# A change to a kernel

A Trainium2 kernel in Tile. Each change is traced through the code before it is run; then its result is given, and at the end why.

## The inputs

From the reference program:

~~~python
D_MODEL = 1024
BATCH = 1
SEQ = 256
DEPTH = 1
GRID_W = 64
CTX_LEN = 256
D_MIX = D_MODEL
GROUP_W = D_MIX // 4
HY_W = GROUP_W
SC_W = GROUP_W
GLA_HEADS = 4
GLA_DV = GROUP_W // GLA_HEADS
GLA_DK = GLA_DV // 2
GLA_QK = GLA_HEADS * GLA_DK
GLA_V = GLA_HEADS * GLA_DV
GLA_RANK = 16
GLA_TAU = 16.0
GDN_HEADS = 4
GDN_DK = GROUP_W // GDN_HEADS
GDN_DV = GDN_DK
GDN_KW = GDN_HEADS * GDN_DK
GDN_VW = GDN_HEADS * GDN_DV
HY_EMB = 33
HY_HID = 64
HY_DECAY_TARGET = 1e-2
HY_FAST_PCT = 0.3
HY_SLOW_PCT = 1.5
CHUNK = 64
N_EXPERTS = 32
TOP_K = 4
D_EXPERT = D_MODEL
SWIGLU_LIMIT = 7.0
SWIGLU_ALPHA = 1.702
LN_EPS = 1e-5
RMS_EPS = 1e-6
L2_EPS = 1e-6
DN_ALPHA = (2 * DEPTH) ** 0.25
DN_BETA = (8 * DEPTH) ** -0.25
HY_COLS = 3 * HY_W
SC_COLS = 3 * SC_W
GLA_COLS = 2 * GLA_QK + 2 * GLA_V + 2 * GLA_RANK
GDN_COLS = 2 * GDN_KW + 2 * GDN_VW + 4 * GDN_HEADS
D_IN = HY_COLS + SC_COLS + GLA_COLS + GDN_COLS
kernel_name = 'hybrid_hyena_conv_gla_gdn_moe_diffusion_trunk'
~~~

The reference program's inputs, by name, type and shape:

~~~text
x: float32 [1, 256, 1024]
c: float32 [1, 1024]
ctx: float32 [1, 256, 1024]
c_ctx: float32 [1024]
w_ada: float32 [1, 1024, 6144]
b_ada: float32 [1, 6144]
w_in: float32 [1, 1024, 3376]
hy_conv_w: float32 [1, 3, 768]
hy_conv_b: float32 [1, 768]
hy_w1: float32 [1, 33, 64]
hy_b1: float32 [1, 64]
hy_w2: float32 [1, 64, 64]
hy_b2: float32 [1, 64]
hy_w3: float32 [1, 64, 64]
hy_b3: float32 [1, 64]
hy_w4: float32 [1, 64, 512]
hy_freq: float32 [1, 3, 64]
hy_d: float32 [1, 256]
sc_conv_w: float32 [1, 3, 256]
gla_w_a: float32 [1, 2, 16, 128]
gla_b_a: float32 [1, 2, 128]
gla_norm_w: float32 [1, 64]
gdn_conv_w: float32 [1, 3, 768]
gdn_a_log: float32 [1, 2, 4]
gdn_dt_bias: float32 [1, 2, 4]
gdn_norm_w: float32 [1, 64]
w_out: float32 [1, 1024, 1024]
ln1_g: float32 [1, 1024]
ln1_b: float32 [1, 1024]
w_router: float32 [1, 1024, 32]
b_router: float32 [1, 32]
w_gate: float32 [1, 32, 1024, 1024]
b_gate: float32 [1, 32, 1024]
w_up: float32 [1, 32, 1024, 1024]
b_up: float32 [1, 32, 1024]
w_down: float32 [1, 32, 1024, 1024]
b_down: float32 [1, 32, 1024]
ln2_g: float32 [1, 1024]
ln2_b: float32 [1, 1024]
~~~

## The kernel

This version passes the check below. Parts that the changes do not touch are left out, as marked.

~~~python
import math
from contextlib import ExitStack
import numpy as np
import concourse.bass as bass
import concourse.tile as tile
from concourse import mybir
from concourse._compat import with_exitstack
F32 = mybir.dt.float32
F32R = mybir.dt.float32r
F16 = mybir.dt.float16
I32 = mybir.dt.int32
U8 = mybir.dt.uint8
AF = mybir.ActivationFunctionType
OP = mybir.AluOpType
AX = mybir.AxisListType
PSUM = bass.MemoryType.PSUM
ET = mybir.EngineType
T = 256
D = 1024
NE = 32
# ... lines 21 to 26 left out
def pack(d):
    off, o, parts = {}, 0, []
# ... lines 29 to 33 left out
def shape_constants():
# ... lines 35 to 40 left out
    gt = (loc[:, None] > loc[None, :]) & same
# ... lines 42 to 48 left out
    sel = np.stack([np.repeat((half == p)[:, None], 64, 1) for p in range(2)], 1).reshape(128, 128)
# ... lines 50 to 72 left out
    for l in range(6):
        b = 1 << l
        pair = (i[:, None] // (2 * b)) == (i[None] // (2 * b))
        up = pair & (i[:, None] % (2 * b) < b) & (i[None] % (2 * b) >= b)
# ... lines 77 to 88 left out
    def fold(x):
        return x.reshape(2, 128, 256).transpose(1, 0, 2)
# ... lines 91 to 103 left out
    dft = np.concatenate([fold(x).reshape(128, -1) for x in (c, s, c.T / 256.0, -s.T / 256.0)], 1)
    return cons, off, cons2, off2, masks, np.ascontiguousarray(flt.astype(np.float32)), np.ascontiguousarray(dft.astype(np.float32))
CONS, COFF, CONS2, COFF2, MASKS, FLT, DFT = shape_constants()
def layouts(inp):
# ... lines 108 to 122 left out
    def conv(w):
        return w.reshape(3, -1, 128).transpose(2, 1, 0).reshape(128, -1)
# ... lines 125 to 131 left out
    vb = {
        'gconv': conv(g['gdn_conv_w'][0]), 'hconv': conv(g['hy_conv_w'][0]), 'hcb': cols(g['hy_conv_b'][0]),
        'sconv': conv(g['sc_conv_w'][0]), 'hyd': cols(g['hy_d'][0]),
# ... lines 135 to 138 left out
    vc = {
        'ln2g': cols(g['ln2_g'][0]), 'ln2b': cols(g['ln2_b'][0]),
        'br': np.broadcast_to(g['b_router'][0][None], (128, 32)),
        'wr': g['w_router'][0].reshape(8, 128, 32).transpose(1, 0, 2).reshape(128, 256),
# ... lines 143 to 146 left out
    B, ob = pack(vb)
    Cc, oc = pack(vc)
    xt = np.stack([g['x'][0].T.reshape(8, 128, T), g['ctx'][0].T.reshape(8, 128, T)], 2)
    arr = {
        'xT': np.ascontiguousarray(xt.transpose(1, 0, 2, 3).reshape(128, 8, 2 * T)),
        'x': np.ascontiguousarray(g['x'][0]),
        'va': A, 'vb': B, 'vc': Cc, 'cons': CONS, 'cons2': CONS2, 'masks': MASKS, 'flt': FLT, 'dft': DFT,
        'rows': np.ascontiguousarray(np.stack([g['ln1_g'][0], g['ln1_b'][0]], 0).reshape(1, 2 * D)),
        'w_ada': g['w_ada'][0], 'w_in': g['w_in'][0], 'w_out': g['w_out'][0],
        'w_gate': g['w_gate'][0], 'w_up': g['w_up'][0], 'w_down': g['w_down'][0], 'b_down': g['b_down'][0],
# ... lines 157 to 159 left out
def trunk(ctx: ExitStack, tc: tile.TileContext, I, out, offs, dbg=None, nexp=NE):
    nc = tc.nc
    V, S_, P_, G_ = nc.vector, nc.scalar, nc.tensor, nc.gpsimd
    oa, ob, oc = offs
    def dump(name, ap):
        if dbg and name in dbg:
            nc.sync.dma_start(dbg[name], ap)
    def width(o):
        return sum(n for _, n in o.values())
    cst = ctx.enter_context(tc.tile_pool(name="cst", bufs=1))
    ringa = ctx.enter_context(tc.tile_pool(name="ringa", bufs=1))
# ... lines 171 to 178 stand in the diff
    def t512(name, dt=F32):
        return tp.tile([128, 512], dt, tag="f2", name=name)
    def t256(name):
        return tp.tile([128, 256], F32, tag="f1", name=name)
    def small(name, n=32):
# ... lines 184 to 195 stand in the diff
    nva = width(oa)
    va, flt = early[:, 0:nva], early[:, nva:nva + 2304]
    load(va, I['va'])
    xT = I['xT'].rearrange("p (g k) t -> g p k t", g=2)
    xus = []
    for i, tag in enumerate(("kvT", "kw")):
        x = fp.tile([128, 4, 512], F32, tag=tag, name=f"xu{i}")
        load(x, xT[i])
        xus.append(x)
    load(flt, I['flt'])
    def A(k):
        o, n = oa[k]
        return va[:, o:o + n]
# ... lines 209 to 217 stand in the diff
    S_.activation(sT, A('c'), AF.Silu)
    mod = cst.tile([128, 6, 8, 2], F32, name="mod")
    bada = cst.tile([128, 48], F32, name="bada")
    V.tensor_copy(bada, A('b_ada'))
    def ada(sec, nv):
        us = load_ada(sec)
# ... lines 224 to 230 stand in the diff
        if sec in (1, 4):
            V.tensor_single_scalar(mod[:, sec, :, 0:nv], mod[:, sec, :, 0:nv], 1.0, op=OP.add)
    ada(0, 2)
    ada(1, 2)
    vb = fp.tile([128, width(ob)], F32, name="vb")
    load(vb, I['vb'])
    cons2 = cst.tile(list(I['cons2'].shape), F32, name="cons2")
    load(cons2, I['cons2'])
    cons = fp.tile(list(I['cons'].shape), F32, name="cons")
    masks = fp.tile(list(I["masks"].shape), U8, name="masks")
# ... lines 241 to 244 left out
    def Cv(k):
        o, n = oc[k]
        return vc[:, o:o + n]
    def C(k):
        if k in COFF2:
            o, n = COFF2[k]
            return cons2[:, o:o + n]
        o, n = COFF[k]
        return cons[:, o:o + n]
    ident = C('ident')
    identr = cst.tile([128, 128], F32R, name="identr")
    V.tensor_copy(identr, ident)
# ... lines 257 to 262 left out
    def sine(dst, ps, lyr):
        a = t256(f"sna{lyr}")[0:64]
        V.tensor_scalar(a, ps[0:64, 0:256], A('hb')[0:64, lyr:lyr + 1], A('hf')[0:64, lyr:lyr + 1], op0=OP.add, op1=OP.mult)
        n = t256(f"snn{lyr}")[0:64]
# ... lines 267 to 271 left out
        S_.activation(dst, a, AF.Sin)
    hid = flt[0:33, 2048:2304]
    for lyr, (wn, kk) in enumerate((('hw1', 33), ('hw2', 64), ('hw3', 64))):
        ps = bank(f"pshy{lyr}")
        P_.matmul(ps[0:64, 0:256], A(wn)[0:kk, :], hid, start=True, stop=True)
        h = t256(f"hid{lyr}")[0:64]
# ... lines 278 to 281 left out
        ps = bank(f"pshk{t}")
# ... lines 283 to 286 left out
    for t in range(2):
        ab = t512(f"habs{t}")
        S_.activation(ab, kfb[:, t], AF.Abs)
        P_.matmul(psl, C('ones'), ab, start=(t == 0), stop=(t == 1))
    l1 = t256("l1")
# ... lines 292 to 295 left out
    G_.tensor_tensor(ks[:, :, 0:256], kfb[:, :, 0:256], kfb[:, :, 256:512], op=OP.add)
    G_.tensor_tensor(ks[:, :, 256:512], kfb[:, :, 256:512], kfb[:, :, 0:256], op=OP.subtract)
    kre = fp.tile([128, 2, 256], F32, tag="kre", name="kre")
    kim = fp.tile([128, 2, 256], F32, tag="kim", name="kim")
    for i, (mat, kdst) in enumerate(((fC, kre), (fS, kim))):
        ps = bank(f"psK{i}")
        for m in range(2):
            for t in range(2):
                P_.matmul(ps[:, m * 256:(m + 1) * 256], mat[:, t, m * 128:(m + 1) * 128], ks[:, t, i * 256:(i + 1) * 256],
                          start=(m == 0 and t == 0), stop=(t == 1), skip_group_check=True)
        V.tensor_tensor(kdst, ps.rearrange("p (m c) -> p m c", m=2), l1.unsqueeze(1).to_broadcast([128, 2, 256]), op=OP.mult)
    xhs = [fp.tile([128, 4, 512], F32R, tag=f"p8{c}", name=f"xh{c}") for c in "ab"]
    xls = [fp.tile([128, 4, 512], F32R, tag=f"p8{c}", name=f"xl{c}") for c in "cd"]
    xh = [xhs[k // 4][:, k % 4] for k in range(8)]
    xl = [xls[k // 4][:, k % 4] for k in range(8)]
    for k in range(8):
        x = xus[k // 4][:, k % 4]
        for s in range(2):
            sl = slice(s * T, (s + 1) * T)
            V.tensor_scalar(x[:, sl], x[:, sl], mod[:, 1, k, s:s + 1], mod[:, 0, k, s:s + 1], op0=OP.mult, op1=OP.add)
        S_.activation(xh[k], x, AF.Copy)
        V.tensor_sub(xl[k], x, xh[k])
# ... lines 318 to 329 stand in the diff
        V.tensor_sub(hl_[:, 1, 0:n], src, hl_[:, 0, 0:n])
        return hl_[:, 0], hl_[:, 1]
    def mm3(ps, ah, al, bh, bl, start, stop):
        P_.matmul(ps, ah, bh, start=start, stop=False, skip_group_check=True)
        P_.matmul(ps, al, bh, start=False, stop=False, skip_group_check=True)
        P_.matmul(ps, ah, bl, start=False, stop=stop, skip_group_check=True)
    def proj_cols(name, u, nch, ntok):
        per = 512 // ntok
# ... lines 338 to 344 stand in the diff
        return dst
# ... lines 346 to 352 stand in the diff
        return dst
    def conv3(dst, src, w, ctx_too, bias=None):
        if bias is None:
            S_.activation(dst, src, AF.Copy, scale=w[:, 1:2])
        else:
            S_.activation(dst, src, AF.Identity, scale=w[:, 1:2], bias=bias)
        regs = [(slice(0, T), 4)] + ([(slice(T, 2 * T), 1)] if ctx_too else [])
        for sl, r in regs:
            d = dst[:, sl].rearrange("p (r t) -> p r t", r=r)
# ... lines 362 to 365 left out
    def rsqrt(dst, src, n, name, mul, eps, post=1.0):
        xe, y, u = small(f"rsx{name}", n), small(f"rsy{name}", n), small(f"rsu{name}", n)
        V.tensor_scalar(xe, src, mul, eps, op0=OP.mult, op1=OP.add)
        S_.activation(y, xe, AF.Ln)
        S_.activation(y, y, AF.Exp, scale=-0.5)
        V.tensor_tensor(u, xe, y, op=OP.mult)
        V.tensor_tensor(u, u, y, op=OP.mult)
        V.tensor_scalar(u, u, -0.5 * post, 1.5 * post, op0=OP.mult, op1=OP.add)
        V.tensor_tensor(dst, y, u, op=OP.mult)
    uA = load_in("uA", [(GDN0 + 256, GDN0 + 768)])
    uB = load_in("uB", [(GLA0 + 128, GLA0 + 512), (GLA0 + 768, GLA0 + 800), (GDN0 + 1024, GDN0 + 1040)])
    load(cons, I['cons'])
    mst = fp.tile(list(I["masks"].shape), I32, tag="hy", name="mst")
    load(mst, I['masks'])
    G_.tensor_copy(masks, mst)
    load(vc, I['vc'])
# ... lines 382 to 385 left out
    for c, ps in enumerate(dA):
        conv3(kvT[:, c], ps, gw[:, 2 + c], True)
        S_.activation(kvT[:, c], kvT[:, c], AF.Silu)
    dB = proj_toks("B", uB, 432, range(4))
    kvs = fp.tile([128, 4, 432], F32, name="kvs")
    for t, ps in enumerate(dB):
        S_.activation(kvs[:, t], ps[:, 0:432], AF.Copy)
    dump('kvs', kvs)
    dC_ = proj_cols("C", uC, 3, 256)
# ... lines 395 to 399 left out
    S_.activation(glq, dC_[2], AF.Copy, scale=32.0 ** -0.5)
    uD = load_in("uD", [(GLA0 + 512, GLA0 + 768), (GDN0 + 768, GDN0 + 1024)])
    dD = proj_toks("D", uD, 512, range(2))
    zr = fp.tile([128, 2, 512], F32, name="zr")
    for t, ps in enumerate(dD):
        S_.activation(zr[:, t], ps, AF.Silu)
    G_.tensor_tensor(zr, zr, Bv('nw').unsqueeze(1).to_broadcast([128, 2, 512]), op=OP.mult)
    yT = yp.tile([128, 8, 256], F32, tag="yT", name="yT")
    uE = load_in("uE", [(SC0, SC0 + 512)])
# ... lines 409 to 415 stand in the diff
    dE = proj_cols("E", uE, 4, 256)
    bgs = fp.tile([128, 4, 256], F32, tag="e4a", name="bgs")
    for c in range(4):
        S_.activation(bgs[:, c], dE[c], AF.Copy)
    dF = proj_cols("F", uF, 4, 256)
    for c in range(2):
        u = t256(f"scu{c}")
        V.tensor_tensor(u, dF[c], bgs[:, 2 + c], op=OP.mult)
        w = t256(f"scw{c}")
        conv3(w, u, sw[:, c], False)
        G_.tensor_tensor(yT[:, 2 + c], w, bgs[:, c], op=OP.mult)
# ... lines 427 to 433 left out
    G_.tensor_tensor(zT, hyu[:, 2:4], hyu[:, 4:6], op=OP.mult)
    ps = bank("pszt")
    for t in range(2):
        for c in range(2):
            P_.transpose(ps[:, t * 256 + c * 128:t * 256 + (c + 1) * 128], zT[:, c, t * 128:(t + 1) * 128], ident)
    S_.activation(zk, ps.rearrange("p (t c) -> p t c", t=2), AF.Copy)
    zf = []
    for i, mat in enumerate((dC, dS)):
        ps = bank(f"psZf{i}")
        for m in range(2):
            for t in range(2):
                P_.matmul(ps[:, m * 256:(m + 1) * 256], mat[:, t, m * 128:(m + 1) * 128], zk[:, t], start=(m == 0 and t == 0), stop=(t == 1), skip_group_check=True)
        zf.append(ps.rearrange("p (m c) -> p m c", m=2))
    def m2(name):
        return t512(name).rearrange("p (m c) -> p m c", m=2)
    yre, ta = m2("yre"), m2("ta")
    V.tensor_tensor(yre, zf[0], kre, op=OP.mult)
    V.tensor_tensor(ta, zf[1], kim, op=OP.mult)
    V.tensor_tensor(yre, yre, ta, op=OP.add)
    yim, tb = m2("yim"), m2("tb")
    V.tensor_tensor(yim, zf[0], kim, op=OP.mult)
    V.tensor_tensor(tb, zf[1], kre, op=OP.mult)
    V.tensor_tensor(yim, yim, tb, op=OP.subtract)
    ps = bank("psyh")
    for c in range(2):
        for m in range(2):
            P_.matmul(ps[:, c * 256:(c + 1) * 256], yre[:, m, c * 128:(c + 1) * 128], dCi[:, m], start=(c == 0 and m == 0), stop=False, skip_group_check=True)
            P_.matmul(ps[:, c * 256:(c + 1) * 256], yim[:, m, c * 128:(c + 1) * 128], dSi[:, m], start=False, stop=(m == 1), skip_group_check=True)
    for c in range(2):
        ya = t256(f"ya{c}")
        V.scalar_tensor_tensor(ya, zT[:, c], Bv('hyd')[:, c:c + 1], ps[:, c * 256:(c + 1) * 256], op0=OP.mult, op1=OP.add)
        G_.tensor_tensor(yT[:, c], ya, hyu[:, c], op=OP.mult)
# ... lines 466 to 471 left out
        for dst, o in ((ga, 416), (gb, 424)):
# ... lines 473 to 475 left out
    S_.activation(t0, t0, AF.Exp, scale=-1.0)
    S_.activation(t0, t0, AF.Ln, bias=1.0)
    V.scalar_tensor_tensor(t0, ga, 0.0, t0, op0=OP.max, op1=OP.add)
    S_.activation(t1, Bv('al'), AF.Exp)
    V.scalar_tensor_tensor(g, t0, -1.0, t1, op0=OP.mult, op1=OP.mult)
    S_.activation(beta, gb, AF.Exp, scale=-1.0)
    V.tensor_single_scalar(beta, beta, 1.0, op=OP.add)
# ... lines 483 to 499 left out
    V.tensor_tensor(bec, nbeta, ecum, op=OP.mult)
# ... lines 501 to 509 left out
        V.tensor_reduce(ss, p8(sq), axis=AX.X, op=OP.add)
        rsqrt(rk, ss, 8, name, 1.0, L2_EPS, post)
        V.tensor_tensor(flat8(dst), p8(ps), rk.unsqueeze(2).to_broadcast([128, 8, 64]), op=OP.mult)
# ... lines 513 to 522 left out
    ps = bank("pstq")
# ... lines 524 to 545 left out
        ps = bank(f"pskT{hp}")
# ... lines 547 to 557 left out
    ps = bank("psqT")
# ... lines 559 to 563 left out
        ps = bank(f"psqeT{d}")
# ... lines 565 to 595 left out
        V.tensor_tensor(p8(gm), m8(strict), sc8(g, s, d), op=OP.mult)
        ps = bank(f"psD{s}{d}")
# ... lines 598 to 601 left out
        G_.tensor_tensor(p8(bm), m8(strict), sc8(nbeta, s, d), op=OP.mult)
        V.tensor_tensor(E, E, bm, op=OP.mult)
# ... lines 604 to 630 left out
    for s, d in groups:
# ... lines 632 to 636 left out
        R = t512(f"R{s}{d}", F16)
        V.tensor_tensor(R, pr, iz, op=OP.add)
# ... lines 639 to 656 left out
        V.tensor_tensor(p8(gm), m8(incl), sc8(g, 0, d), op=OP.mult)
        ps = bank(f"psDT{d}")
# ... lines 659 to 661 left out
        G_.tensor_tensor(p8(E), p8(E), m8(incl), op=OP.mult)
# ... lines 663 to 667 left out
    for s in (1, 0):
        for i in range(4):
            last = s == 0 and i == 3
# ... lines 671 to 751 left out
        ps = bank(f"pssmT{tt}")
# ... lines 753 to 760 left out
        S_.activation(x0, x0, AF.Exp, scale=-1.0)
        S_.activation(x0, x0, AF.Ln, bias=1.0)
        V.scalar_tensor_tensor(gtok[:, tt], pg_[:, 0:256], 0.0, x0, op0=OP.min, op1=OP.subtract)
    gkT = t256("gkT")
    ps = bank("psgkT")
# ... lines 766 to 771 left out
    for d in range(2):
        ps = bank(f"psgE{d}")
# ... lines 774 to 781 left out
        col = 63 if d == 0 else 0
# ... lines 783 to 785 left out
        ps = bank(f"psgr{d}")
# ... lines 787 to 799 left out
    for h in range(4):
        ps = bank(f"psgA{h}")
        hs = slice(32 * h, 32 * h + 32)
        for d in range(2):
            for t in range(2):
                P_.matmul(ps[:, (d * 2 + t) * 128:(d * 2 + t + 1) * 128], gkm[hs, d, t], gqm[hs, d, t, 0], start=True, stop=True, skip_group_check=True)
        for d in range(2):
            V.copy_predicated(gAT[:, h, d], bdm[:, d].unsqueeze(1).to_broadcast([128, 2, 128]), ps[:, d * 256:(d + 1) * 256].rearrange("p (t x) -> p t x", t=2))
    pog = bank("psog")
    for t in range(2):
        for h in range(4):
            for d in range(2):
                P_.matmul(pog[:, t * 256 + h * 64:t * 256 + h * 64 + 64], gAT[:, h, d, t], kvs[:, t, 128 + h * 64:192 + h * 64],
                          start=(t == 0 and h == 0 and d == 0), stop=False, skip_group_check=True)
    for d in range(2):
        ps = bank(f"psgS{d}")
        for t in range(2, 4):
            P_.matmul(ps[:, 0:256], gke[:, d, t], kvs[:, t, 128:384], start=(t == 2), stop=(t == 3))
        cur = fp.tile([128, 256], F32, tag="gS", name=f"gS{d}0", bufs=3)
        V.tensor_tensor(cur, ps[:, 0:256], C('glabd'), op=OP.mult)
        for n in range(4):
            c = n if d == 0 else 3 - n
            t, p = c // 2, c % 2
            ph = slice(p * 64, p * 64 + 64)
            P_.matmul(pog[ph, t * 256:(t + 1) * 256], gqm[:, d, t, 1, ph], cur, start=False, stop=True, skip_group_check=True)
# ... lines 825 to 828 left out
            nxt = fp.tile([128, 256], F32, tag="gS", name=f"gS{d}{n + 1}", bufs=3)
            V.scalar_tensor_tensor(nxt, cur, glast[:, d, t, p:p + 1], pu[:, 0:256], op0=OP.mult, op1=OP.add)
            G_.tensor_tensor(nxt, nxt, C('glabd'), op=OP.mult)
            cur = nxt
    ogl = fp.tile([128, 2, 4, 64], F32, tag="kre", name="ogl")
    S_.activation(ogl, pog.rearrange("p (t h e) -> p t h e", t=2, h=4), AF.Copy)
    ada(2, 1)
    ada(4, 1)
    ada(3, 1)
    for w, o in enumerate((ogl.rearrange("p t h e -> p t (h e)"), ogd.rearrange("p t h a e -> p t (h a e)"))):
        sq = t512(f"sqo{w}")
        S_.activation(sq.rearrange("p (t x) -> p t x", t=2), o, AF.Square)
        ss, rr = small(f"sso{w}", 8), small(f"rro{w}", 8)
        V.tensor_reduce(ss, p8(sq), axis=AX.X, op=OP.add)
        rsqrt(rr, ss, 8, f"o{w}", 1.0 / 64.0, RMS_EPS)
        o3 = o.rearrange("p t (h e) -> p (t h) e", e=64)
        V.tensor_tensor(o3, o3, rr.unsqueeze(2).to_broadcast([128, 8, 64]), op=OP.mult)
        V.tensor_tensor(o, o, zr[:, :, w * 256:(w + 1) * 256], op=OP.mult)
        ps = bank(f"psyT{w}")
        for c in range(2):
            for t in range(2):
                P_.transpose(ps[:, c * 256 + t * 128:c * 256 + (t + 1) * 128], o[:, t, c * 128:(c + 1) * 128], ident)
        S_.activation(yT[:, 4 + 2 * w:6 + 2 * w], ps.rearrange("p (c t) -> p c t", c=2), AF.Copy)
# ... lines 852 to 869 stand in the diff
                P_.matmul(ps[:, c * 128:(c + 1) * 128], col[:, 4 * n + c:4 * n + c + 1].to_broadcast([128, 128]), ident, start=True, stop=True, skip_group_check=True)
            S_.activation(dst[:, n * 512:(n + 1) * 512], ps, AF.Copy)
    xres = late.tile([128, 2, D], F32, name="xres")
    hl = late.tile([128, 2, D], F32, name="hl")
    load(xres, I['x'].rearrange("(t p) d -> p t d", p=128))
    rows = lp.tile([128, 2, D], F32, name="rows")
    load(rows, I['rows'].to_broadcast([128, 2 * D]).rearrange("p (a d) -> p a d", a=2))
    g1row = lp.tile([128, D], F32, name="g1row")
    sgain = lp.tile([128, D], F32, name="sgain")
    sbias = lp.tile([128, D], F32, name="sbias")
    row_of(g1row, mod[:, 2, :, 0])
    row_of(sgain, mod[:, 4, :, 0])
    row_of(hl[:, 0], mod[:, 3, :, 0])
    G_.tensor_tensor(sbias, rows[:, 1], sgain, op=OP.mult)
    G_.tensor_tensor(sbias, sbias, hl[:, 0], op=OP.add)
    G_.tensor_tensor(sgain, rows[:, 0], sgain, op=OP.mult)
    po = [[bank(f"po{t}{n}") for n in range(2)] for t in range(2)]
    korder = [2, 3, 0, 1, 4, 5, 6, 7]
    for k in korder:
        yy = st.tile([128, 2, 512], F32R, tag="hl", name=f"yy{k}")
        yh, yl = yy[:, 0, 0:256], yy[:, 1, 0:256]
# ... lines 891 to 897 stand in the diff
    def normalise(buf, name):
        bs = small(f"bs{name}", 12)
        for n in range(2):
            V.bn_stats(bs[:, 6 * n:6 * n + 6], buf[:, n * 512:(n + 1) * 512])
        mv, rs = small(f"mv{name}", 2), small(f"rsd{name}", 1)
        V.bn_aggr(mv, bs)
        rsqrt(rs, mv[:, 1:2], 1, name, 1.0, LN_EPS)
        V.tensor_scalar(buf, buf, mv[:, 0:1], rs, op0=OP.subtract, op1=OP.mult)
    for t in range(2):
        for n in range(2):
            ns = slice(n * 512, (n + 1) * 512)
            w = t512(f"gy{t}{n}")
            V.tensor_tensor(w, po[t][n], g1row[:, ns], op=OP.mult)
            V.scalar_tensor_tensor(xres[:, t, ns], xres[:, t, ns], ALPHA, w, op0=OP.mult, op1=OP.add)
    for t in range(2):
        normalise(xres[:, t], f"a{t}")
# ... lines 914 to 935 stand in the diff
    dump('lg', lg)
    for t in range(2):
        top, eqm, pre, rem, den = small(f"top{t}", 8), small(f"eqm{t}"), small(f"pre{t}"), small(f"rem{t}", 2), small(f"den{t}", 1)
        V.max(top, lg[:, t])
        V.tensor_scalar(sel[:, t], lg[:, t], top[:, 3:4], None, op0=OP.is_gt)
        V.tensor_scalar(eqm, lg[:, t], top[:, 3:4], None, op0=OP.is_equal)
        V.tensor_reduce(rem[:, 0:1], sel[:, t], axis=AX.X, op=OP.add)
        V.tensor_scalar(rem[:, 0:1], rem[:, 0:1], -1.0, 4.0, op0=OP.mult, op1=OP.add)
        V.tensor_tensor_scan(pre, C('ones')[:, 0:NE], eqm, 0.0, OP.mult, OP.add)
        V.scalar_tensor_tensor(eqm, pre, rem[:, 0:1], eqm, op0=OP.is_le, op1=OP.mult)
        V.tensor_tensor(sel[:, t], sel[:, t], eqm, op=OP.add)
        V.tensor_single_scalar(rem[:, 1:2], top[:, 0:1], -1.0, op=OP.mult)
        S_.activation(cw[:, t], lg[:, t], AF.Exp, bias=rem[:, 1:2])
        V.tensor_tensor(cw[:, t], cw[:, t], sel[:, t], op=OP.mult)
        V.tensor_reduce(den, cw[:, t], axis=AX.X, op=OP.add)
# ... lines 951 to 954 left out
    P_.matmul(prk[:, 0:NE], C('ups'), sel[:, 0], start=True, stop=True, skip_group_check=True)
    P_.matmul(prk[:, NE:2 * NE], C('ups'), sel[:, 1], start=True, stop=False, skip_group_check=True)
    P_.matmul(prk[:, NE:2 * NE], C('ones'), sel[:, 0], start=False, stop=True, skip_group_check=True)
    pct = bank("pct")
    for t in range(2):
        P_.matmul(pct[0:1, 0:NE], C('ones')[:, 0:1], sel[:, t], start=(t == 0), stop=(t == 1))
    V.tensor_copy(cnt, pct[0:1, 0:NE])
    V.scalar_tensor_tensor(rank, prk[:, 0:2 * NE].rearrange("p (t e) -> p t e", t=2), 1.0, sel, op0=OP.add, op1=OP.mult)
    V.tensor_single_scalar(rank, rank, -1.0, op=OP.add)
    dump('rank', rank)
    bd = lp.tile([NE, D], F32, name="bd")
    load(bd, I['b_down'])
    acc = yp.tile([128, 2, D], F32, tag="yT", name="acc")
    ps = bank("pscwT")
    for t in range(2):
        P_.transpose(ps[0:NE, t * 128:(t + 1) * 128], cw[:, t], ident)
    cwT = lp.tile([NE, 256], F32, name="cwT")
    V.tensor_copy(cwT, ps[0:NE, 0:256])
    for t in range(2):
        for n in range(2):
            ps = bank(f"psbd{t}{n}")
            P_.matmul(ps, cwT[:, t * 128:(t + 1) * 128], bd[:, n * 512:(n + 1) * 512], start=True, stop=True)
            S_.activation(acc[:, t, n * 512:(n + 1) * 512], ps, AF.Copy)
    for t in range(2):
        G_.tensor_tensor(xres[:, t], xres[:, t], rows[:, 0], op=OP.mult)
# ... lines 980 to 1071 stand in the diff
    arrays, offs = layouts(inputs)
    nc = bacc.Bacc("TRN2", target_bir_lowering=False, num_devices=1)
    feed, aps = {}, {}
    for name, a in arrays.items():
        a = np.ascontiguousarray(a)
        feed[f"in_{name}"] = a
        aps[name] = nc.dram_tensor(f"in_{name}", a.shape, mybir.dt.from_np(a.dtype), kind="ExternalInput").ap()
    o = nc.dram_tensor("out_0", (T, D), F32, kind="ExternalOutput").ap()
# ... lines 1080 to 1082 left out
    return np.asarray(r.results[0]["out_0"]).reshape(1, T, D)
~~~

## The check

Each version is built for the chip and then run in the instruction-level simulator with its race detector on. The run must end, and the outputs must be finite and agree with the reference within bounds. A version can fail by a data race, a semaphore race, a deadlock, NaN or inf, wrong values, a read of memory that it has not written, or a refusal by the build. The simulator fills memory that was never written with NaN and refuses most reads of bytes that still belong to an earlier tile. Tile gives a tile its slot at its first write; tiles of one tag take their slots in the order in which the code first writes them, while other ready work may be reordered; a deadlock over slots is found when the kernel is built.

## Change 1, to the kernel above

~~~diff
--- before.py
+++ after.py
@@ -171,8 +171,8 @@
     yp = ctx.enter_context(tc.tile_pool(name="yp", bufs=1))
     st = ctx.enter_context(tc.tile_pool(name="st", bufs=3))
     tp = ctx.enter_context(tc.tile_pool(name="tp", bufs=4))
-    psum = ctx.enter_context(tc.tile_pool(name="psum", bufs=8, space=PSUM))
-    front = ExitStack()
+    front, pfront = ExitStack(), ExitStack()
+    psum = pfront.enter_context(tc.tile_pool(name="psum", bufs=8, space=PSUM))
     fp = front.enter_context(tc.tile_pool(name="fp", bufs=1))
     def bank(name):
         return psum.tile([128, 512], F32, tag="b", name=name)
@@ -184,12 +184,12 @@
         return tp.tile([128, 32], F32, tag="sm", name=name, bufs=12)[:, 0:n]
     def p8(ap):
         return ap.rearrange("p (x e) -> p x e", e=64)
-    slots = [(ringa, "r0"), (ringa, "r1")]
+    slots = [(ringa, f"r{i}") for i in range(4)]
     nunit = [0]
     def unit(name):
         pool, tag = slots[nunit[0] % len(slots)]
         nunit[0] += 1
-        return pool.tile([128, 4096], F32, tag=tag, name=name)
+        return pool.tile([128, 2048], F32, tag=tag, name=name)
     def load(dst, src):
         nc.sync.dma_start(dst, src)
     early = fp.tile([128, 3136], F32, tag="early", name="early_in")
@@ -209,9 +209,9 @@
     w_ada = I['w_ada'].rearrange("(k p) f -> p k f", p=128)
     def load_ada(sec):
         us = []
-        for h in range(2):
-            u = unit(f"ada{sec}_{h}").rearrange("p (k f) -> p k f", k=4)
-            load(u, w_ada[:, 4 * h:4 * h + 4, sec * D:(sec + 1) * D])
+        for h in range(4):
+            u = unit(f"ada{sec}_{h}").rearrange("p (k f) -> p k f", k=2)
+            load(u, w_ada[:, 2 * h:2 * h + 2, sec * D:(sec + 1) * D])
             us.append(u)
         return us
     sT = cst.tile([128, 16], F32, name="sT")
@@ -224,7 +224,7 @@
         ps = bank(f"psada{sec}")
         for k in range(8):
             for c in range(8):
-                P_.matmul(ps[:, 2 * c:2 * c + nv], us[k // 4][:, k % 4, c * 128:(c + 1) * 128], sT[:, 2 * k:2 * k + nv],
+                P_.matmul(ps[:, 2 * c:2 * c + nv], us[k // 2][:, k % 2, c * 128:(c + 1) * 128], sT[:, 2 * k:2 * k + nv],
                           start=(k == 0 and c == 0), stop=(k == 7), skip_group_check=True)
         pv = ps[:, 0:16].rearrange("p (c v) -> p c v", v=2)[:, :, 0:nv]
         V.tensor_tensor(mod[:, sec, :, 0:nv], pv, bada[:, 8 * sec:8 * sec + 8].unsqueeze(2).to_broadcast([128, 8, nv]), op=OP.add)
@@ -318,12 +318,15 @@
     w_in = I['w_in'].rearrange("(k p) f -> p k f", p=128)
     def load_in(name, pieces):
         n = sum(b - a for a, b in pieces)
-        u = unit(name)[:, 0:8 * n].rearrange("p (k f) -> p k f", k=8)
-        o = 0
-        for a, b in pieces:
-            load(u[:, :, o:o + b - a], w_in[:, :, a:b])
-            o += b - a
-        return u
+        us = []
+        for h in range(2):
+            u = unit(f"{name}{h}")[:, 0:4 * n].rearrange("p (k f) -> p k f", k=4)
+            o = 0
+            for a, b in pieces:
+                load(u[:, :, o:o + b - a], w_in[:, 4 * h:4 * h + 4, a:b])
+                o += b - a
+            us += [u[:, k] for k in range(4)]
+        return us
     def split(src, n, name):
         hl_ = st.tile([128, 2, 512], F32R, tag="hl", name=f"hl{name}")
         S_.activation(hl_[:, 0, 0:n], src, AF.Copy)
@@ -338,7 +341,7 @@
         banks = [bank(f"pp_{name}{i}") for i in range((nch + per - 1) // per)]
         dst = [banks[c // per][:, (c % per) * ntok:(c % per + 1) * ntok] for c in range(nch)]
         for k in range(8):
-            hi, lo = split(u[:, k, 0:nch * 128], nch * 128, f"{name}{k}")
+            hi, lo = split(u[k][:, 0:nch * 128], nch * 128, f"{name}{k}")
             for c in range(nch):
                 cs = slice(c * 128, (c + 1) * 128)
                 mm3(dst[c], hi[:, cs], lo[:, cs], xh[k][:, 0:ntok], xl[k][:, 0:ntok], k == 0 and c % per == 0, k == 7)
@@ -346,7 +349,7 @@
     def proj_toks(name, u, n, tiles):
         dst = [bank(f"pt_{name}{t}") for t in tiles]
         for k in range(8):
-            hi, lo = split(u[:, k, 0:n], n, f"{name}{k}")
+            hi, lo = split(u[k][:, 0:n], n, f"{name}{k}")
             for d, t in zip(dst, tiles):
                 ts = slice(t * 128, (t + 1) * 128)
                 mm3(d[:, 0:n], xh[k][:, ts], xl[k][:, ts], hi[:, 0:n], lo[:, 0:n], k == 0, k == 7)
@@ -409,7 +412,7 @@
     uF = load_in("uF", [(SC0 + 512, SC0 + 768), (HY0, HY0 + 256)])
     uG = load_in("uG", [(HY0 + 256, HY0 + 768)])
     dft = unit("dft")
-    load(dft[:, 0:2048], I['dft'])
+    load(dft, I['dft'])
     dC, dS, dCi, dSi = (d3(dft, i) for i in range(4))
     sw = Bv('sconv').rearrange("p (c w) -> p c w", w=3)
     hw = Bv('hconv').rearrange("p (c w) -> p c w", w=3)
@@ -852,18 +855,18 @@
     dump('yT', yT)
     w_out = I['w_out'].rearrange("(k p) f -> p k f", p=128)
     uO = []
-    for h in range(2):
-        u = unit(f"wout{h}").rearrange("p (k f) -> p k f", k=4)
-        load(u, w_out[:, 4 * h:4 * h + 4])
+    for h in range(4):
+        u = unit(f"wout{h}").rearrange("p (k f) -> p k f", k=2)
+        load(u, w_out[:, 2 * h:2 * h + 2])
         uO.append(u)
     front.close()
     late = ctx.enter_context(tc.tile_pool(name="late", bufs=1))
     ringb = ctx.enter_context(tc.tile_pool(name="ringb", bufs=1))
     ln = ExitStack()
     lp = ln.enter_context(tc.tile_pool(name="lp", bufs=1))
-    slots[:] = [(ringb, f"r{i}") for i in range(2, 7)] + slots
+    slots[:] = [(ringb, f"r{i}") for i in range(4, 8)] + slots
     nunit[0] = 0
-    def row_of(dst, col):
+    def row_of(dst, col, bank=bank):
         for n in range(2):
             ps = bank("psrow")
             for c in range(4):
@@ -891,7 +894,7 @@
         S_.activation(yh, yT[:, k], AF.Copy)
         V.tensor_sub(yl, yT[:, k], yh)
         for n in range(2):
-            hi, lo = split(uO[k // 4][:, k % 4, n * 512:(n + 1) * 512], 512, f"o{k}{n}")
+            hi, lo = split(uO[k // 2][:, k % 2, n * 512:(n + 1) * 512], 512, f"o{k}{n}")
             for t in range(2):
                 ts = slice(t * 128, (t + 1) * 128)
                 mm3(po[t][n], yh[:, ts], yl[:, ts], hi, lo, k == korder[0], k == korder[-1])
@@ -914,22 +917,21 @@
         V.tensor_tensor(hl[:, t], xres[:, t], sgain, op=OP.mult)
         V.tensor_tensor(hl[:, t], hl[:, t], sbias, op=OP.add)
     dump('hl', hl)
-    hlT = lp.tile([128, 8, 256], F32, name="hlT")
+    hlT = [st.tile([128, 4, 256], F32, tag="hl", name=f"hlT{i}") for i in range(2)]
     for k2 in range(4):
         ps = bank(f"pshlT{k2}")
         for i in range(2):
             for t in range(2):
                 P_.transpose(ps[:, i * 256 + t * 128:i * 256 + (t + 1) * 128], hl[:, t, (2 * k2 + i) * 128:(2 * k2 + i + 1) * 128], ident)
-        S_.activation(hlT[:, 2 * k2:2 * k2 + 2], ps.rearrange("p (k t) -> p k t", k=2), AF.Copy)
+        S_.activation(hlT[k2 // 2][:, 2 * k2 % 4:2 * k2 % 4 + 2], ps.rearrange("p (k t) -> p k t", k=2), AF.Copy)
     psr = bank("psr")
     wr = Cv('wr').rearrange("p (k e) -> p k e", e=NE)
     for t in range(2):
         for k in range(8):
-            P_.matmul(psr[:, t * NE:(t + 1) * NE], hlT[:, k, t * 128:(t + 1) * 128], wr[:, k], start=(t == 0 and k == 0), stop=(k == 7), skip_group_check=True)
+            P_.matmul(psr[:, t * NE:(t + 1) * NE], hlT[k // 4][:, k % 4, t * 128:(t + 1) * 128], wr[:, k], start=(t == 0 and k == 0), stop=(k == 7), skip_group_check=True)
     cw = cst.tile([128, 2, NE], F32, name="cw")
     rank = cst.tile([128, 2, NE], F32, name="rank")
     cnt = cst.tile([1, NE], I32, name="cnt")
-    lg, sel = small("lg0"), small("sel0")
     lg = lp.tile([128, 2, NE], F32, name="lg")
     sel = lp.tile([128, 2, NE], F32, name="sel")
     V.tensor_tensor(lg, psr[:, 0:2 * NE].rearrange("p (t e) -> p t e", t=2), Cv('br').unsqueeze(1).to_broadcast([128, 2, NE]), op=OP.add)
@@ -980,92 +982,257 @@
         G_.tensor_tensor(xres[:, t], xres[:, t], rows[:, 1], op=OP.add)
         G_.tensor_single_scalar(xres[:, t], xres[:, t], ALPHA, op=OP.mult)
     ln.close()
-    ringc = ctx.enter_context(tc.tile_pool(name="ringc", bufs=1))
-    extra = [(ringc, f"r{i}") for i in range(7, 9)]
+    pfront.close()
+    ep = ctx.enter_context(tc.tile_pool(name="ep", bufs=1))
+    psm = ExitStack()
+    pm = psm.enter_context(tc.tile_pool(name="pm", bufs=2, space=PSUM))
     bgv = Cv('bg').rearrange("p (c e) -> p c e", e=NE)
     buv = Cv('bu').rearrange("p (c e) -> p c e", e=NE)
-    def expert_block(e, b, us):
-        tg = f"{e}_{b}"
-        Sm = t256(f"Sm{tg}").rearrange("p (t a s) -> p t a s", t=2, a=2)
+    eye2 = ep.tile([128, 64], F32, name="eye2")
+    V.tensor_tensor(eye2, ident[:, 0:64], ident[:, 64:128], op=OP.add)
+    def pbank(tag, name):
+        return pm.tile([128, 512], F32, tag=tag, name=name)
+    def c8(ap):
+        return ap.rearrange("p (c s) -> p c s", c=8)
+    R = [unit(f"ring{i}") for i in range(len(slots))]
+    lead_parts = [[ep.tile([128, 2048], F32R, name=f"{n}{i}") for n in ("HI", "LO")] for i in range(2)]
+    parts = {}
+    X = [ep.tile([128, 8, 128], F32R, name=f"X{i}") for i in range(2)]
+    ST = [ep.tile([128, 256], F32R, name=f"ST{i}") for i in range(2)]
+    Yh, Yl, Hf = (st.tile([128, D], F32R, tag="hl", name=n) for n in ("Yh", "Yl", "Hf"))
+    H = Hf.rearrange("p (k s) -> p k s", k=8)
+    pD = [pm.tile([128, 512], F32, tag=f"d{n}", name=f"pD{n}", bufs=1) for n in range(2)]
+    def raw(e, i):
+        return R[(12 * e + i) % len(R)]
+    def fetch(u):
+        e, i = divmod(u, 12)
+        if e < nexp:
+            wv = I[('w_gate', 'w_up', 'w_down')[i // 4]][e].rearrange("(k p) f -> p k f", p=128)
+            load(raw(e, i).rearrange("p (k f) -> p k f", k=2), wv[:, i % 4 * 2:i % 4 * 2 + 2])
+    def next_fetch(e, i):
+        fetch(12 * e + i + len(R))
+    def hilo(e, i, eng):
+        if i % 4 < 2:
+            parts[i] = lead_parts[i % 4]
+        else:
+            parts[i] = [ep.tile([128, 2048], F32R, tag="cv", name=f"{n}{e}_{i}", bufs=4) for n in ("HI", "LO")]
+        hi, lo = parts[i]
+        S_.activation(hi, raw(e, i), AF.Copy)
+        eng.tensor_sub(lo, raw(e, i), hi)
+    def onehot(dst, e, lo, n):
         for t in range(2):
-            V.tensor_scalar(Sm[:, t], C('iota')[:, 64 * b:64 * b + 64].unsqueeze(1).to_broadcast([128, 2, 64]), rank[:, t, e:e + 1], None, op0=OP.is_equal)
-        px = bank(f"px{tg}")
+            for d in dst:
+                V.tensor_scalar(d[t], C('iota')[:, lo:lo + n], rank[:, t, e:e + 1], None, op0=OP.is_equal)
+    def to_slots(Sm, ST, name):
+        ps = pbank("s", f"pst{name}")
+        for t in range(2):
+            P_.transpose(ps[:, t * 128:(t + 1) * 128], Sm[:, t], ident)
+        S_.activation(ST, ps[:, 0:256], AF.Copy)
+    def gather(e):
+        Sm = t256(f"Sm{e}").rearrange("p (t s) -> p t s", t=2)
+        onehot([[Sm[:, t, 0:64] for t in range(2)], [Sm[:, t, 64:128] for t in range(2)]], e, 0, 64)
+        px = pbank("s", f"px{e}")
         for k in range(8):
             for t in range(2):
-                P_.matmul(px[:, k * 64:k * 64 + 64], hl[:, t, k * 128:(k + 1) * 128], Sm[:, t, 0], start=(k == 0 and t == 0), stop=(t == 1), skip_group_check=True)
-        xe = t512(f"xe{tg}")
-        S_.activation(xe, px, AF.Copy)
-        pst = bank(f"pst{tg}")
-        for t in range(2):
-            P_.transpose(pst[:, t * 128:(t + 1) * 128], Sm[:, t].rearrange("p a s -> p (a s)"), ident)
-        ST = tp.tile([128, 256], F32R, tag="ST", name=f"ST{tg}", bufs=2)
-        S_.activation(ST, pst[:, 0:256], AF.Copy)
-        def mat(u2, rhs, name):
-            ps = bank(f"{name}{tg}")
-            for k in range(8):
-                for c in range(8):
-                    P_.matmul(ps[:, c * 64:c * 64 + 64], u2[k // 4][:, k % 4, c * 128:(c + 1) * 128], rhs[:, k * 64:k * 64 + 64], start=(k == 0 and c == 0), stop=(k == 7), skip_group_check=True)
-            return ps
-        pG = mat(us[0:2], xe, "pG")
-        gt = t512(f"gt{tg}")
-        V.tensor_tensor(p8(gt), p8(pG), bgv[:, :, e:e + 1].to_broadcast([128, 8, 64]), op=OP.add)
-        V.tensor_single_scalar(gt, gt, 7.0, op=OP.min)
-        sg = t512(f"sg{tg}")
-        S_.activation(sg, gt, AF.Sigmoid, scale=1.702)
-        V.tensor_tensor(gt, gt, sg, op=OP.mult)
-        pU = mat(us[2:4], xe, "pU")
-        h = t512(f"h{tg}")
-        V.tensor_tensor(p8(h), p8(pU), buv[:, :, e:e + 1].to_broadcast([128, 8, 64]), op=OP.add)
-        V.tensor_scalar(h, h, 7.0, -7.0, op0=OP.min, op1=OP.max)
-        V.scalar_tensor_tensor(h, h, 1.0, gt, op0=OP.add, op1=OP.mult)
-        pY = mat(us[4:6], h, "pY")
-        Yr = st.tile([128, 8, 128], F32R, tag="hl", name=f"Yr{tg}")
-        S_.activation(Yr[:, :, 0:64], p8(pY), AF.Copy)
-        V.tensor_sub(Yr[:, :, 64:128], p8(pY), Yr[:, :, 0:64])
-        Yt = st.tile([128, D], F32R, tag="hl", name=f"Yt{tg}")
-        for n in range(2):
-            ps = bank(f"pyt{tg}{n}")
-            for c in range(4):
-                P_.matmul(ps[:, c * 128:(c + 1) * 128], Yr[:, 4 * n + c], identr, start=True, stop=True, skip_group_check=True)
-            S_.activation(Yt[:, n * 512:(n + 1) * 512], ps, AF.Copy)
+                P_.matmul(px[:, k * 64:k * 64 + 64], hl[:, t, k * 128:(k + 1) * 128], Sm[:, t, 0:64], start=(k == 0 and t == 0), stop=(t == 1), skip_group_check=True)
+        x = X[e % 2]
+        S_.activation(x[:, :, 0:64], c8(px), AF.Copy)
+        V.tensor_sub(x[:, :, 64:128], c8(px), x[:, :, 0:64])
+        to_slots(Sm, ST[e % 2], str(e))
+    def scatter(e, st_, tg):
         for n in range(2):
             ns = slice(n * 512, (n + 1) * 512)
             for t in range(2):
-                ps = bank(f"psc{tg}{n}{t}")
-                P_.matmul(ps, ST[:, t * 128:(t + 1) * 128], Yt[:, ns], start=True, stop=True)
+                ps = pbank("s", f"psc{tg}{n}{t}")
+                P_.matmul(ps, st_[:, t * 128:(t + 1) * 128], Yh[:, ns], start=True, stop=False)
+                P_.matmul(ps, st_[:, t * 128:(t + 1) * 128], Yl[:, ns], start=False, stop=True)
                 V.scalar_tensor_tensor(acc[:, t, ns], ps, cw[:, t, e:e + 1], acc[:, t, ns], op0=OP.mult, op1=OP.add)
-    engs = [ET.PE, ET.Activation, ET.DVE]
+    def split_y(pD):
+        for n in range(2):
+            ns = slice(n * 512, (n + 1) * 512)
+            S_.activation(Yh[:, ns], pD[n], AF.Copy)
+            V.tensor_sub(Yl[:, ns], pD[n], Yh[:, ns])
+    def swiglu_gate(g, e, n, tg):
+        gt, sg = t512(f"gt{tg}")[:, 0:8 * n], t512(f"sg{tg}")[:, 0:8 * n]
+        V.tensor_tensor(c8(gt), g, bgv[:, :, e:e + 1].to_broadcast([128, 8, n]), op=OP.add)
+        V.tensor_single_scalar(gt, gt, 7.0, op=OP.min)
+        S_.activation(sg, gt, AF.Sigmoid, scale=1.702)
+        V.tensor_tensor(gt, gt, sg, op=OP.mult)
+        return gt
+    def swiglu_up(u, gt, e, n, tg):
+        h = t512(f"h{tg}")[:, 0:8 * n]
+        V.tensor_tensor(c8(h), u, buv[:, :, e:e + 1].to_broadcast([128, 8, n]), op=OP.add)
+        V.tensor_scalar(h, h, 7.0, -7.0, op0=OP.min, op1=OP.max)
+        V.scalar_tensor_tensor(h, h, 1.0, gt, op0=OP.add, op1=OP.mult)
+        return h
+    def expert_64(e, before, fill):
+        def moving(S2, i0, i, ps):
+            hi, lo = parts[i]
+            for kk in range(2):
+                k = 2 * (i - i0) + kk
+                for n in range(2):
+                    for w in (hi, lo):
+                        P_.matmul(ps[n], S2[:, k], w[:, kk * 1024 + n * 512:kk * 1024 + (n + 1) * 512],
+                                  start=(k == 0 and w is hi), stop=(k == 7 and w is lo), skip_group_check=True)
+        def evac(ps, name):
+            s = ep.tile([128, D], F32, tag="gu", name=f"{name}{e}", bufs=2)
+            for n in range(2):
+                S_.activation(s[:, n * 512:(n + 1) * 512], ps[n], AF.Copy)
+            return s
+        def fold(s, tag, name):
+            ps = pbank(tag, f"{name}{e}")
+            for c in range(8):
+                P_.matmul(ps[:, c * 64:c * 64 + 64], s[:, c * 128:(c + 1) * 128], eye2, start=True, stop=True, skip_group_check=True)
+            return ps
+        def conv(i):
+            hilo(e, i, V)
+            next_fetch(e, i)
+        for i in range(2):
+            next_fetch(e, i)
+        x = X[e % 2]
+        pG = [pbank("g", f"pG{e}{n}") for n in range(2)]
+        moving(x, 0, 0, pG)
+        moving(x, 0, 1, pG)
+        before()
+        for i in (2, 3):
+            conv(i)
+            moving(x, 0, i, pG)
+        conv(4)
+        conv(5)
+        sG = evac(pG, "sG")
+        pU = [pbank("u", f"pU{e}{n}") for n in range(2)]
+        moving(x, 4, 4, pU)
+        fG = fold(sG, "s", "fG")
+        moving(x, 4, 5, pU)
+        conv(6)
+        moving(x, 4, 6, pU)
+        gt = swiglu_gate(c8(fG), e, 64, f"{e}")
+        conv(7)
+        moving(x, 4, 7, pU)
+        conv(8)
+        sU = evac(pU, "sU")
+        fU = fold(sU, "g", "fU")
+        conv(9)
+        fill()
+        h = swiglu_up(c8(fU), gt, e, 64, f"{e}")
+        S_.activation(H[:, :, 0:64], c8(h), AF.Copy)
+        V.tensor_sub(H[:, :, 64:128], c8(h), H[:, :, 0:64])
+        moving(H, 8, 8, pD)
+        moving(H, 8, 9, pD)
+        for i in (10, 11):
+            conv(i)
+            moving(H, 8, i, pD)
+    def expert_any(e, before, fill, halves):
+        XB, HB = (ep.tile([128, 2, 8, 128], F32, tag="cv", name=f"{n}{e}{halves}", bufs=4) for n in ("XB", "HB"))
+        STs = [ST[e % 2]] + [ep.tile([128, 256], F32R, tag="STB", name=f"STB{e}", bufs=1)] * (halves - 1)
+        before()
+        for j in range(halves):
+            Sm = t256(f"SmB{e}{j}").rearrange("p (t s) -> p t s", t=2)
+            onehot([[Sm[:, t] for t in range(2)]], e, 128 * j, 128)
+            for k2 in range(2):
+                px = pbank("s", f"pxB{e}{j}{k2}")
+                for k in range(4):
+                    for t in range(2):
+                        P_.matmul(px[:, k * 128:k * 128 + 128], hl[:, t, (4 * k2 + k) * 128:(4 * k2 + k + 1) * 128], Sm[:, t], start=(k == 0 and t == 0), stop=(t == 1), skip_group_check=True)
+                S_.activation(XB[:, j, 4 * k2:4 * k2 + 4], px.rearrange("p (k s) -> p k s", k=4), AF.Copy)
+            to_slots(Sm, STs[j], f"B{e}{j}")
+        def mat(i0, name):
+            ps = [[pbank("gu"[j], f"{name}{e}{j}{n}{halves}") for n in range(2)] for j in range(halves)]
+            for k in range(8):
+                for c in range(8):
+                    for j in range(halves):
+                        P_.matmul(ps[j][c // 4][:, c % 4 * 128:(c % 4 + 1) * 128], raw(e, i0 + k // 2)[:, k % 2 * 1024 + c * 128:k % 2 * 1024 + (c + 1) * 128], XB[:, j, k],
+                                  start=(k == 0 and c % 4 == 0), stop=(k == 7), skip_group_check=True)
+                if k % 2:
+                    next_fetch(e, i0 + k // 2)
+            return ps
+        def bias(v, c0):
+            return v[:, c0:c0 + 4, e:e + 1].to_broadcast([128, 4, 128])
+        def c4(ap):
+            return ap.rearrange("p (c s) -> p c s", c=4)
+        ps = mat(0, "pGB")
+        for j in range(halves):
+            for n in range(2):
+                gt = HB[:, j, 4 * n:4 * n + 4]
+                sg = c4(t512(f"sgB{e}{j}{n}"))
+                V.tensor_tensor(gt, c4(ps[j][n]), bias(bgv, 4 * n), op=OP.add)
+                V.tensor_single_scalar(gt, gt, 7.0, op=OP.min)
+                S_.activation(sg, gt, AF.Sigmoid, scale=1.702)
+                V.tensor_tensor(gt, gt, sg, op=OP.mult)
+        ps = mat(4, "pUB")
+        fill()
+        for j in range(halves):
+            for n in range(2):
+                gt = HB[:, j, 4 * n:4 * n + 4]
+                up = c4(t512(f"upB{e}{j}{n}"))
+                V.tensor_tensor(up, c4(ps[j][n]), bias(buv, 4 * n), op=OP.add)
+                V.tensor_scalar(up, up, 7.0, -7.0, op0=OP.min, op1=OP.max)
+                V.scalar_tensor_tensor(gt, up, 1.0, gt, op0=OP.add, op1=OP.mult)
+        dst = [pD, [pbank("g", f"pDB{e}{n}") for n in range(2)] if halves == 2 else None]
+        for k in range(8):
+            for j in range(halves):
+                for n in range(2):
+                    P_.matmul(dst[j][n], HB[:, j, k], raw(e, 8 + k // 2)[:, k % 2 * 1024 + n * 512:k % 2 * 1024 + (n + 1) * 512], start=(k == 0), stop=(k == 7), skip_group_check=True)
+            if k % 2:
+                next_fetch(e, 8 + k // 2)
+        if halves == 2:
+            split_y(dst[1])
+            scatter(e, STs[1], f"B{e}")
+    def lead(e):
+        if e < nexp:
+            for i in range(2):
+                hilo(e, i, G_)
+    engs = [ET.PE, ET.Activation, ET.DVE, ET.Pool, ET.SP]
     with tc.manual_schedule():
+        for a in [Yh, Yl, Hf, X[1][:, 0], ST[1]]:
+            V.tensor_copy(a[:, 0:2], ident[:, 0:2])
+        for p in pD:
+            V.memset(p[:, 0:2], 0.0)
+        for u in range(len(R)):
+            fetch(u)
+        gather(0)
+        lead(0)
         for e in range(nexp):
-            us = []
-            for nm in ('w_gate', 'w_up', 'w_down'):
-                wv = I[nm][e].rearrange("(k p) f -> p k f", p=128)
-                for h in range(2):
-                    if extra and nunit[0] == len(slots):
-                        slots.extend(extra)
-                        extra = []
-                    u = unit(f"{nm}{e}_{h}").rearrange("p (k f) -> p k f", k=4)
-                    load(u, wv[:, 4 * h:4 * h + 4])
-                    us.append(u)
+            def before():
+                if e:
+                    split_y(pD)
+                    scatter(e - 1, ST[1 - e % 2], str(e))
+            def fill():
+                if e + 1 < nexp:
+                    gather(e + 1)
             val = nc.values_load_multi_w_load_instructions(cnt[0:1, e:e + 1], engines=engs, min_val=0, max_val=T,
                                                            skip_runtime_bounds_check_because="a count of at most 256 tokens")[1][0]
-            expert_block(e, 0, us)
-            for b in range(1, 4):
-                with tc.If(val > 64 * b):
-                    expert_block(e, b, us)
-            if e == nexp - 2:
-                ada(5, 1)
-        tail = unit("tail").rearrange("p (a d) -> p a d", d=D)
-        row_of(tail[:, 0], mod[:, 5, :, 0])
-        row_of(tail[:, 1], Cv('ln2g'))
-        row_of(tail[:, 2], Cv('ln2b'))
+            with tc.If(val < 65) as few:
+                expert_64(e, before, fill)
+                lead(e + 1)
+            with few.Else():
+                with tc.If(val < 129) as some:
+                    expert_any(e, before, fill, 1)
+                    lead(e + 1)
+                with some.Else():
+                    expert_any(e, before, fill, 2)
+                    lead(e + 1)
+        split_y(pD)
+        scatter(nexp - 1, ST[(nexp - 1) % 2], "last")
+        us = load_ada(5)
+        pa = pbank("g", "psada5")
+        for k in range(8):
+            for c in range(8):
+                P_.matmul(pa[:, c:c + 1], us[k // 2][:, k % 2, c * 128:(c + 1) * 128], sT[:, 2 * k:2 * k + 1],
+                          start=(k == 0 and c == 0), stop=(k == 7), skip_group_check=True)
+        V.tensor_tensor(mod[:, 5, :, 0], pa[:, 0:8], bada[:, 40:48], op=OP.add)
+        rows2 = [ep.tile([128, D], F32, tag="gu", name=f"row{i}", bufs=2) for i in range(2)]
+        rows2.append(st.tile([128, D], F32, tag="hl", name="row2"))
+        for i, col in enumerate((mod[:, 5, :, 0], Cv('ln2g'), Cv('ln2b'))):
+            row_of(rows2[i], col, lambda nm: pbank("u", nm))
         for t in range(2):
-            V.tensor_tensor(acc[:, t], acc[:, t], tail[:, 0], op=OP.mult)
+            V.tensor_tensor(acc[:, t], acc[:, t], rows2[0], op=OP.mult)
             V.tensor_tensor(acc[:, t], acc[:, t], xres[:, t], op=OP.add)
             normalise(acc[:, t], f"f{t}")
-            V.tensor_tensor(acc[:, t], acc[:, t], tail[:, 1], op=OP.mult)
-            V.tensor_tensor(acc[:, t], acc[:, t], tail[:, 2], op=OP.add)
+            V.tensor_tensor(acc[:, t], acc[:, t], rows2[1], op=OP.mult)
+            V.tensor_tensor(acc[:, t], acc[:, t], rows2[2], op=OP.add)
             load(out[t * 128:(t + 1) * 128], acc[:, t])
+    psm.close()
 def kernel(**inputs):
     import concourse.bacc as bacc
     from concourse.bass_utils import run_bass_kernel_spmd
~~~

### Trace

1. Hunks in order.
- Pools: `psum` moves to `pfront`.
- `slots`: two 16 KiB tags become four 8 KiB tags `r0..r3`; units are `[128, 2048]`.
- `load_ada`, `ada`: four quarters, index `k // 2`, `k % 2`.
- `load_in` returns eight per-k views from two units; `proj_cols` and `proj_toks` index `u[k]`.
- `dft` fills a unit.
- `w_out`: four units; `ringb` gets `r4..r7`; `row_of` gains a `bank` argument.
- `hlT` moves to two `st` tiles of tag `hl`; two unused `small` tiles go.
- Expert phase: `psum` closed, `ep` and `pm` opened, a fixed ring `R`, hi/lo splits, three branches per expert, a new tail.

2. Front units. `load_in` takes `4 * n` of 2048 elements, so n ≤ 512. uA has 512, uB 384+32+16 = 432, uE, uF and uG 512 each. DFT has 4 × 2 × 256 = 2048 columns, exactly `load(dft, I['dft'])`. Fits.

3. Front ring order. ada(0) and ada(1) each use 0-3; uA 0,1; uB 2,3; uC 0,1 (its load is left out, its use is printed); uD 2,3; uE 0,1; uF 2,3; uG 0,1; dft 2. Does uG, traced before `dE`, block something `dE` needs? It waits for uE's reads. Those need uE and the `xh`/`xl` tiles, all written earlier. dft waits for uF, whose load precedes uG's. No cycle. ada(2) then starts at slot 3, held by uF's second half, read by `dF`. Closed.

4. `hlT`. Each tile is 4 × 256 × 4 = 4096 bytes, the size of an `hl` tile; two of three slots are used. For k2=3, `2 * k2 % 4` is 2, so tile 1 gets columns 2:4, matching `k // 4`, `k % 4` for k=6,7. All eight chunks are written before `psr`.

5. PSUM. `s`, `g`, `u` at two banks plus `d0`, `d1` at one give 8 banks, with the old pool closed first. `psum` closes while `late` and `ringb`, entered later, remain open; those are SBUF pools and the PSUM pool lies in the other memory. SBUF pools nest: `fp` closes before `late`, `lp` closes before `ep`.

6. SBUF in the expert phase, per partition. `ep`: eye2 256, lead parts 4×8192 = 32768, X 8192, ST 2048, cv 32768, gu 8192, STB 1024: 85248. Rings 8×8192 = 65536. late 16384, yT 8192, st 12288, tp 8192+4096+1536 = 13824. Sum 201472. Visible `cst` plus the printed pieces of vc and cons2: mod 384, bada 192, sT 64, identr 512, cw and rank 512, cnt 128, four constants 2560, vc 3264: 7616. Total 209088, against about 208 KiB = 212992 by the Trainium skill's SBUF page. The old phase had nine 16384 slots, 147456, plus late 16384, yT 8192, st 12288, tp 13824 and ST 2048 = 200192. Growth is 1280 bytes, with 3904 left for unseen tiles. Some `cst` entries are left out, so this is a residual risk rather than a finding.

7. Weight ring. `len(R)` is 8, and unit u sits at u % 8. `next_fetch(e, i)` loads 12e+i+8 into the slot that (e,i) used. Preload is 0..7. Expert 0: units 0,1 are read by `lead(0)`, then refetched as 8,9; conv(2) reads 2, then fetches 10; conv(11) reads 11 (slot 3), then fetches 19. For e=1, raw(1,0) is unit 12, slot 4, fetched by `next_fetch(0, 4)`, before `lead(1)`. For e=31, unit 383 was fetched by (31,3) as 372+3+8; later requests have e = 32 and are skipped. Every slot is refetched after its read in program order, and Tile tracks the overlap.

8. Do the branches leave the same ring state? `expert_any` calls `mat(0)` and `mat(4)`, each fetching after odd k for four units, and the down loop does the same for 8..11: twelve fetches, like `expert_64`. `expert_any` reads raw(e,0) directly; `lead(e)` did not refetch it. Same state.

9. Split tiles. Units 0,1, 4,5 and 8,9 share `lead_parts`. conv(4) follows `moving(x, 0, 0, pG)`; conv(8) follows `moving(x, 4, 4, pU)`; `lead(e+1)` follows moving 8 and 9. In tag `cv`, units 2,3 take all four slots; 6 needs 2's pair, read already; 7 needs 3's; 10 and 11 need 6's and 7's. All releases precede in program order, so the manual order makes no cycle. `XB` and `HB` take two of the slots and end in their branch.

10. Banks under the fixed order. pG takes both `g`; sG drains it before `fU` asks for `g`. pU takes both `u` and is drained by sU. `fG` holds one `s` until `swiglu_gate`, before `fill()`. In `expert_any`, pGB is read by the gate block before `mat(4)` reuses `g`; pUB is read before pDB. With halves=2, j=1 uses `u`. No wait points forward.

11. Arithmetic of the 64 path. X[:, k] is hi in columns 0:64 and lo in 64:128, so PSUM rows 0-63 hold hi products and 64-127 lo products. `eye2` is 1 at p=j and p=64+j; the fold sums both and turns to [feature, 64]. For pD no fold is used; `Sm` has its one-hot repeated in 64:128, so `ST` sums both halves in `scatter`. Each bank has its first start at k=0 with `w is hi`; the next `lo` matmul accumulates. In `px` only k=0,t=0 starts, in one bank; other columns find clear bits and overwrite, as the PSUM page states.

12. Wide path. `onehot(..., 128 * j, 128)` reads iota up to 256, as the old b=3 slice did. `to_slots` replaces ST[e%2] with 128 distinct slots, matching pD's 128 rows. `mat` starts each bank at c%4==0. Counts ≤64, ≤128 and ≤256 are split by `val < 65` and `val < 129`; one-hots of unused slots are zero.

13. Is pD or ST overwritten before use? `before()` splits pD and scatters with ST[1-e%2] ahead of the down matmuls, and `fill()` writes that ST only afterwards. With halves=2, the second half goes through Yh/Yl at once and pD remains for the next expert. The final `split_y` covers expert 31.

14. Are persistent tiles first written inside a branch? Yh, Yl, Hf, X[1], ST[1] get a two-column copy, pD a memset, R its fetches, X[0] and ST[0] `gather(0)`, lead parts `lead(0)`. Full contents are written before reads: X[1] by gather(1), H in both halves.

15. Operands. GpSimd touches only SBUF in `hilo(..., G_)`. PSUM writes are fp32. VectorE takes at most one PSUM tensor input in `split_y`, `gather` and the bias adds. `engs` adds Pool and SP, both now used inside the branches.

16. Tail. `load_ada(5)` reuses `r4..r7` after their last weight reads. Only k=0,c=0 starts `pa`; eight single columns match `bada[:, 40:48]`. rows2 takes both `gu` slots and one `hl` slot after the last scatter. `row_of` fills both 512 halves.

17. Nothing followed to a failure. The riskiest access is the down-projection pD carried across branches; `split_y(pD)` in `before()` precedes its next start, and the initial memset gives it its slot outside. Remaining doubts are the SBUF margin and DMAs inside If/Else. The forecast is a pass.

Verdict before the run: it passes the check (chance of passing: 77 in 100).

### Result

The version passed the check.

## Why change 1 passed

A near version was refused by the build:

~~~text
ValueError: Not enough space for pool "ep" with 59.25 kb per partition, max_allocated=0 in MemoryType.SB. There was 54.90625 kb per partition left
  Pool allocated at kernel.py:986
  line 1234, in kernel: trunk(tc, aps, o, offs)
~~~

From that version to this one (the hunks that bear on the fault; 7 others are left out):

~~~diff
--- before.py
+++ after.py
@@ -865,5 +865,5 @@
     ln = ExitStack()
     lp = ln.enter_context(tc.tile_pool(name="lp", bufs=1))
-    slots[:] = [(ringb, f"r{i}") for i in range(4, 12)] + slots
+    slots[:] = [(ringb, f"r{i}") for i in range(4, 8)] + slots
     nunit[0] = 0
     def row_of(dst, col, bank=bank):
@@ -995,18 +995,29 @@
     def c8(ap):
         return ap.rearrange("p (c s) -> p c s", c=8)
-    R = [unit(f"ring{i}") for i in range(12)]
-    HI = [ep.tile([128, 2048], F32R, name=f"HI{i}") for i in range(4)]
+    R = [unit(f"ring{i}") for i in range(len(slots))]
+    lead_parts = [[ep.tile([128, 2048], F32R, name=f"{n}{i}") for n in ("HI", "LO")] for i in range(2)]
+    parts = {}
     X = [ep.tile([128, 8, 128], F32R, name=f"X{i}") for i in range(2)]
     ST = [ep.tile([128, 256], F32R, name=f"ST{i}") for i in range(2)]
-    Yh, Yl = (ep.tile([128, D], F32R, name=n) for n in ("Yh", "Yl"))
+    Yh, Yl, Hf = (st.tile([128, D], F32R, tag="hl", name=n) for n in ("Yh", "Yl", "Hf"))
+    H = Hf.rearrange("p (k s) -> p k s", k=8)
     pD = [pm.tile([128, 512], F32, tag=f"d{n}", name=f"pD{n}", bufs=1) for n in range(2)]
-    def fetch(e, i):
+    def raw(e, i):
+        return R[(12 * e + i) % len(R)]
+    def fetch(u):
+        e, i = divmod(u, 12)
         if e < nexp:
             wv = I[('w_gate', 'w_up', 'w_down')[i // 4]][e].rearrange("(k p) f -> p k f", p=128)
-            load(R[i].rearrange("p (k f) -> p k f", k=2), wv[:, i % 4 * 2:i % 4 * 2 + 2])
-    def hilo(i, eng):
-        hi, u = HI[i % 4], R[i]
-        S_.activation(hi, u, AF.Copy)
-        eng.tensor_sub(u.bitcast(F32R), u, hi)
+            load(raw(e, i).rearrange("p (k f) -> p k f", k=2), wv[:, i % 4 * 2:i % 4 * 2 + 2])
+    def next_fetch(e, i):
+        fetch(12 * e + i + len(R))
+    def hilo(e, i, eng):
+        if i % 4 < 2:
+            parts[i] = lead_parts[i % 4]
+        else:
+            parts[i] = [ep.tile([128, 2048], F32R, tag="cv", name=f"{n}{e}_{i}", bufs=4) for n in ("HI", "LO")]
+        hi, lo = parts[i]
+        S_.activation(hi, raw(e, i), AF.Copy)
+        eng.tensor_sub(lo, raw(e, i), hi)
     def onehot(dst, e, lo, n):
         for t in range(2):
@@ -1112,7 +1124,5 @@
             moving(H, 8, i, pD)
     def expert_any(e, before, fill, halves):
-        for i in range(2):
-            V.tensor_tensor(R[i], R[i], HI[i].bitcast(F32), op=OP.add)
-        XB, HB = (HI[i].bitcast(F32).rearrange("p (j k s) -> p j k s", j=2, k=8) for i in (2, 3))
+        XB, HB = (ep.tile([128, 2, 8, 128], F32, tag="cv", name=f"{n}{e}{halves}", bufs=4) for n in ("XB", "HB"))
         STs = [ST[e % 2]] + [ep.tile([128, 256], F32R, tag="STB", name=f"STB{e}", bufs=1)] * (halves - 1)
         before()
~~~

The tight place that tells these two versions apart is SBUF space for `ep`. The build message decides the rule: a pool must fit in what the open pools leave per partition.

In the near version, `ep` held `eye2` 256, four `HI` 32768, `X` 8192, `ST` 2048, `Yh` and `Yl` 8192, `gu` 8192 and `STB` 1024 bytes. That is 60672 bytes, exactly the 59.25 kb in the message. `ringb` held eight units under `range(4, 12)`, which left 54.90625 kb, so 4.34375 kb were missing.

This version writes `range(4, 8)`, which returns four units of 8192 bytes and leaves 86.90625 kb. Its `ep` drops `HI`, `Yh` and `Yl` (40960 bytes) and adds `lead_parts` and four `cv` slots (65536 bytes). The total is 85248 bytes, 83.25 kb, so 3.65625 kb remain. `Yh`, `Yl` and `Hf` fill the three existing `hl` slots of `st`, and `XB` and `HB` reuse `cv`.

The smaller ring stays correct because `raw` and `fetch` both index modulo `len(R)`, and `next_fetch` loads unit 12e+i+8 into the slot of unit 12e+i after its reads in program order. The hi/lo parts live outside the ring, so a refetch cannot touch them. The build refusal shows only the space limit; the near version's ring of 12 was not run.

The trace in hindsight. The forecast was right. Step 6 decided it: 201472 bytes for the pools, 85248 of them in `ep`, 1280 more than before. Its 3904 bytes left came from visible `cst` tiles and rested on left-out lines for the constants and `vc`; the near message gives 3744 bytes, so 160 bytes lay outside its sum if the limit is 212992. Step 3 also used the left-out `uC` load. Steps 7 to 10 and 13 close the ring, `cv`, bank and `pD` risks. The pass settles the two doubts of step 17, the SBUF margin and DMAs inside If/Else, for the build and simulator only; a chip was not run.

To carry over. When a ring of buffers is cut to make room for split copies, add up the new pool in bytes against what the open pools leave, then check that every unit's refetch comes after the last read of the slot it reuses, in each branch.
